# A change to a kernel

A Trainium2 kernel in Tile. Each change is traced through the code before it is run; then its result is given, and at the end why.

## The inputs

From the reference program:

~~~python
D_MODEL = 1024
BATCH = 1
SEQ = 1024
DEPTH = 1
PLE_DIM = 256
EPS = 1e-6
GMLP_WIDTH = 1024
GMLP_GROUPS = 4
GMLP_GROUP_DIM = GMLP_WIDTH // GMLP_GROUPS
GMLP_CHUNK = 128
HGRN_HEADS = 8
HGRN_KEY_DIM = 128
HGRN_VAL_DIM = 128
HGRN_FORGET_WIDTH = HGRN_HEADS * HGRN_KEY_DIM
HGRN_WIDTH = HGRN_HEADS * HGRN_VAL_DIM
HGRN_CHUNK = 32
COL_SIZES = (GMLP_WIDTH, GMLP_WIDTH, GMLP_WIDTH, HGRN_FORGET_WIDTH, HGRN_FORGET_WIDTH, HGRN_WIDTH, HGRN_WIDTH, D_MODEL, D_MODEL)
IN_COLS = sum(COL_SIZES)
SPLIT_POINTS = tuple(int(c) for c in np.cumsum(COL_SIZES)[:-1])
kernel_name = "hybrid_gmlp_hgrn2_gated_block"
_first_inputs = setup_inputs
_narrow_inputs = setup_inputs
~~~

The reference program's inputs, by name, type and shape:

~~~text
x: float32 [1, 1024, 1024]
p: float32 [1, 1, 1024, 256]
w_in: float32 [1, 1024, 9216]
gmlp_ln_g: float32 [1, 1024]
gmlp_ln_b: float32 [1, 1024]
gmlp_w_s: float32 [1, 4, 128, 128]
gmlp_b_s: float32 [1, 4, 128]
hgrn_lb_logits: float32 [2, 1024]
hgrn_norm_g: float32 [1, 8, 128]
w_branch_a: float32 [1, 1024, 1024]
w_branch_b: float32 [1, 1024, 1024]
w_out: float32 [1, 1024, 1024]
g_pre: float32 [1, 1024]
g_post: float32 [1, 1024]
w_ple: float32 [1, 256, 1024]
w_ple_gate: float32 [1, 1024, 1024]
b_ple_gate: float32 [1, 1024]
g_ple: float32 [1, 1024]
~~~

## The kernel

This version passes the check below. Parts that the changes do not touch are left out, as marked.

~~~python
from contextlib import ExitStack
import concourse.bass as bass
import concourse.tile as tile
from concourse import mybir
from concourse.masks import make_identity
from concourse._compat import with_exitstack
F32 = mybir.dt.float32
F32R = mybir.dt.float32r
I32 = mybir.dt.int32
U8 = mybir.dt.uint8
AF = mybir.ActivationFunctionType
ALU = mybir.AluOpType
AX = mybir.AxisListType
P = 128
T = 1024
D = 1024
NK = D // P
NT = T // P
NH = 8
RAWS = 3
UNITS = 4
QS = 7
KS = 5
WARM = 4
EPS = 1e-6
QSCALE = 128.0 ** -0.5
COL_U, COL_V, COL_ZA, COL_Q, COL_F, COL_I, COL_ZB, COL_AA, COL_AB = range(0, 9 * 1024, 1024)
@with_exitstack
def hybrid_block(
    ctx: ExitStack,
    tc: tile.TileContext,
    x: bass.AP,
    p: bass.AP,
    w_in: bass.AP,
    gmlp_ln_g: bass.AP,
    gmlp_ln_b: bass.AP,
    gmlp_w_s: bass.AP,
    gmlp_b_s: bass.AP,
    hgrn_lb_logits: bass.AP,
    hgrn_norm_g: bass.AP,
    w_branch_a: bass.AP,
    w_branch_b: bass.AP,
    w_out: bass.AP,
    g_pre: bass.AP,
    g_post: bass.AP,
    w_ple: bass.AP,
    w_ple_gate: bass.AP,
    b_ple_gate: bass.AP,
    g_ple: bass.AP,
    out: bass.AP,
):
    nc = tc.nc
    x, p, w_in, out = x[0], p[0, 0], w_in[0], out[0]
    w_branch_a, w_branch_b, w_out = w_branch_a[0], w_branch_b[0], w_out[0]
    w_ple, w_ple_gate, gmlp_w_s = w_ple[0], w_ple_gate[0], gmlp_w_s[0]
    def pool(name, **kw):
        stack = ExitStack()
        return stack, stack.enter_context(tc.tile_pool(name=name, **kw))
    base = ctx.enter_context(tc.tile_pool(name="base", bufs=1))
    dram = ctx.enter_context(tc.tile_pool(name="dram", bufs=1, space=bass.MemoryType.DRAM))
    psd = ctx.enter_context(tc.tile_pool(name="psd", bufs=4, space=bass.MemoryType.PSUM))
    pss = ctx.enter_context(tc.tile_pool(name="pss", bufs=4, space=bass.MemoryType.PSUM))
    wst, wp = pool("wp", bufs=2)
    b_sp = [dram.tile([P, T], F32, name=f"b_sp{j}") for j in range(8)]
    ga_sp = [dram.tile([P, T], F32, name=f"ga_sp{j}") for j in range(8)]
    bf_sp = [dram.tile([P, 2, T], F32, name=f"bf_sp{j}") for j in range(4)]
    v_sp = [dram.tile([P, 8, P], F32, name=f"v_sp{j}") for j in range(8)]
    f_sp = [dram.tile([P, T], F32, name=f"f_sp{j}") for j in range(8)]
    q_sp = [dram.tile([P, T], F32, name=f"q_sp{j}") for j in range(8)]
    u_sp = [dram.tile([P, T], F32, name=f"u_sp{j}") for j in range(8)]
    vn_sp = [dram.tile([P, 8, 256], F32, name=f"vn_sp{j}") for j in range(4)]
    af_sp = {n: dram.tile([P, 4, 512], F32, name=f"af_{n}") for n in ("b11", "b21", "b22", "t1", "t2", "t3", "t4")}
    ma_sp = [dram.tile([P, T], F32, name=f"ma_sp{j}") for j in range(8)]
    wT_sp = dram.tile([P, 4, P], F32, name="wT_sp")
    badd_sp = dram.tile([P, 8, P], F32, name="badd_sp")
    wo_sp = {n: dram.tile([P, 4, 512], F32, name=f"wo_{n}") for n in ("t1", "t2", "t3", "t4")}
    e_sp = [dram.tile([P, 2, D], F32, name=f"e_sp{t}") for t in range(NT // 2)]
    gb_sp = [dram.tile([P, T], F32, name=f"gb_sp{j}") for j in range(8)]
    ident = base.tile([P, P], F32, name="ident")
    cst, cp = pool("consts", bufs=1)
    sst, sp = pool("setup", bufs=1)
    warm = sp.tile([P, 512], F32, name="warm")
    nc.vector.memset(warm, 0.0)
    tiny = base.tile([P, 1], F32, name="tiny")
    nc.vector.memset(tiny, 0.0)
    nc.scalar.activation(out=tiny, in_=tiny, func=AF.Exp)
    rows_g = sp.tile([8, P], F32, name="rows_g")
    nc.sync.dma_start(out=rows_g, in_=g_pre.rearrange("o (k c) -> (o k) c", c=P))
    make_identity(nc, ident)
    def small():
        return pss.tile([P, 512], F32, tag="small", name="small")
    for _ in range(WARM):
        wps = small()
        nc.tensor.matmul(out=wps, lhsT=warm[:, 0:P], rhs=warm, start=True, stop=True)
    def transpose(o, i):
        n = i.shape[0]
        nc.tensor.transpose(out=o, in_=i, identity=ident[:n, :n])
    def rsqrt(pl, v, n, tag):
        y = pl.tile([P, n], F32, tag=f"{tag}y", name=f"{tag}y")
        a = pl.tile([P, n], F32, tag=f"{tag}a", name=f"{tag}a")
        vh = pl.tile([P, n], F32, tag=f"{tag}v", name=f"{tag}v")
        nc.vector.tensor_scalar(out=y.bitcast(I32), in0=v.bitcast(I32), scalar1=-0.5,
                                scalar2=float(0x5F3759DF), op0=ALU.mult, op1=ALU.add)
        nc.vector.tensor_scalar(out=vh, in0=v, scalar1=-0.5, scalar2=None, op0=ALU.mult)
        for _ in range(3):
            if n == 1:
                nc.vector.scalar_tensor_tensor(out=a, in0=y, scalar=y[:, 0:1], in1=vh, op0=ALU.mult, op1=ALU.mult)
            else:
                nc.vector.tensor_tensor(out=a, in0=y, in1=y, op=ALU.mult)
                nc.vector.tensor_tensor(out=a, in0=a, in1=vh, op=ALU.mult)
            nc.vector.scalar_tensor_tensor(out=y, in0=a, scalar=1.5, in1=y, op0=ALU.add, op1=ALU.mult)
        return y
    def rms_scale(pl, ssq, n, width, tag):
        v = pl.tile([P, n], F32, tag=f"{tag}m", name=f"{tag}m")
        nc.vector.tensor_scalar(out=v, in0=ssq, scalar1=1.0 / width, scalar2=EPS, op0=ALU.mult, op1=ALU.add)
        return rsqrt(pl, v, n, tag)
    def split(hi, lo, src):
        nc.scalar.copy(out=hi, in_=src)
        nc.vector.tensor_tensor(out=lo, in0=src, in1=hi.bitcast(F32), op=ALU.subtract)
    def split_dve(hi, lo, src):
        nc.vector.tensor_copy(out=hi, in_=src)
        nc.vector.tensor_tensor(out=lo, in0=src, in1=hi.bitcast(F32), op=ALU.subtract)
    def weight_load(src):
        raw = wp.tile([P, NK, P], F32, tag="raw", name="raw", bufs=RAWS)
        nc.sync.dma_start(out=raw, in_=src.rearrange("(k p) c -> p k c", p=P))
        return raw
    def unit(k):
        return [wp.tile([P, 512], F32R, tag=n, name=n, bufs=UNITS).rearrange("p (k c) -> p k c", k=k)
                for n in ("hi", "lo")]
    def weight_split(raw, splitter):
        parts = []
        for kh in range(2):
            parts.append(unit(4))
            splitter(*parts[-1], raw[:, 4 * kh:4 * kh + 4, :])
        return (lambda k: parts[k // 4][0][:, k % 4, :]), (lambda k: parts[k // 4][1][:, k % 4, :])
    def weights(src):
        return weight_split(weight_load(src), split)
    def accumulate(ps, w, act, parts):
        wh, wl = w
        xh, xl = act
        for k in range(NK):
            steps = [(wh, xl), (wh, xh), (wl, xh)]
            for i, (wt, a) in enumerate(steps):
                for c0, n in parts:
                    nc.tensor.matmul(out=ps[c0 // 512][:, c0 % 512:c0 % 512 + n], lhsT=wt(k), rhs=a(k, c0, n),
                                     start=(k == 0 and i == 0), stop=(k == NK - 1 and i == 2))
    def sum_t1(eng, t1, b11, b12):
        eng.tensor_tensor(out=t1, in0=b12, in1=b11, op=ALU.subtract)
    def sum_t3(eng, t3, b12, b22):
        eng.tensor_tensor(out=t3, in0=b22, in1=b12, op=ALU.subtract)
    def sum_t24(eng, t2, t4, b21, b22, t1):
        eng.tensor_tensor(out=t2, in0=b22, in1=t1, op=ALU.subtract)
        eng.tensor_tensor(out=t4, in0=b21, in1=t2, op=ALU.subtract)
    def big():
        return psd.tile([P, 512], F32, tag="big", name="big")
    def dense_tile():
        return big(), big()
    def wide_load(w, kh, c0, pl=None, tag="raw"):
        raw = (pl or wp).tile([P, 4, 256], F32, tag=tag, name=tag, bufs=RAWS)
        nc.sync.dma_start(out=raw, in_=w[kh * 512:(kh + 1) * 512, c0:c0 + 256].rearrange("(k p) c -> p k c", p=P))
        return raw
    def units_of(a, splitter):
        parts = []
        for k in (0, 2):
            parts.append(unit(2))
            splitter(*parts[-1], a[:, k:k + 2, :])
        return lambda k: tuple(x_[:, k % 2, :] for x_ in parts[k // 2])
    def token_tile(o, lhs, rhs, first, last, **kw):
        (ah, al), (hi, lo) = lhs, rhs
        nc.tensor.matmul(out=o, lhsT=al, rhs=hi, start=first, stop=False, **kw)
        nc.tensor.matmul(out=o, lhsT=ah, rhs=lo, start=False, stop=False, **kw)
        nc.tensor.matmul(out=o, lhsT=ah, rhs=hi, start=False, stop=last, **kw)
    def cols(w, c0, j):
        return w[:, c0 + j * P:c0 + (j + 1) * P]
    xa, xp = pool("xa", bufs=1, side="right")
    def slot(pl, tag, shape, name):
        return [pl.tile(shape, F32R, tag=f"{tag}{n}", name=f"{name}{n}") for n in "hl"]
    xb, xq = pool("xb", bufs=1, side="right")
    blk = {(i, j): slot(xp, f"x{i}{j}", [P, 4, 512], f"h{i}{j}") for i in range(2) for j in range(2)}
    def h_part(n):
        return lambda k, c0, w: blk[k // 4, c0 // 512][n][:, k % 4, c0 % 512:c0 % 512 + w]
    hT = h_part(0), h_part(1)
    col = cp.tile([P, 32], F32, name="col")
    lb = cp.tile([P, NH], F32, name="lb")
    qg = cp.tile([P, NH], F32, name="qg")
    mu_r = cp.tile([P, 8], F32, name="mu_r")
    rv = cp.tile([P, 8], F32, name="rv")
    oml = cp.tile([P, NH], F32, name="oml")
    ones = cp.tile([P, P], F32, name="ones")
    mask0 = cp.tile([P, 8, 16], U8, name="mask0")
    masks = {(H, d): cp.tile([P, 64 * (4 - d)], U8, name=f"mask{H}_{d}") for H in (2, 8) for d in (1, 2, 3)}
    dmask = cp.tile([P, 8, 32], U8, name="dmask")
    pins = xq.tile([P, NT, 256], F32, tag="t1h", name="pins")
    wple = [sp.tile([P, 2, D], F32R, name=f"wple{n}") for n in "hl"]
    p_ready = []
    for tp in range(4):
        nc.sync.dma_start(out=pins[:, 2 * tp:2 * tp + 2, :],
                          in_=p[tp * 256:(tp + 1) * 256, :].rearrange("(t p) c -> p t c", p=P))
        if tp % 3 == 0:
            s = slice(tp // 3 * 512, tp // 3 * 512 + 512)
            raw = wp.tile([P, 2, 512], F32, tag="raw", name="raw", bufs=RAWS)
            nc.sync.dma_start(out=raw, in_=w_ple[:, s].rearrange("(k p) c -> p k c", p=P))
            split(*(a[:, :, s] for a in wple), raw)
        pt = small()
        for t in range(2):
            for k in range(2):
                transpose(pt[:, (2 * t + k) * P:(2 * t + k + 1) * P], pins[:, 2 * tp + t, k * P:(k + 1) * P])
        p_ready.append(unit(4))
        split(*p_ready[-1], pt.rearrange("p (k t) -> p k t", k=4))
    def embedding(h, tp):
        ph, pl = p_ready[tp]
        ev = xq.tile([P, 2, 512], F32, tag=("t2h", "t2l")[tp % 2], name="ev")
        s = slice(h * 512, (h + 1) * 512)
        for t in range(2):
            pe = big()
            for k in range(2):
                for i, (w, a) in enumerate(((wple[0], pl), (wple[1], ph), (wple[0], ph))):
                    nc.tensor.matmul(out=pe, lhsT=a[:, 2 * t + k, :], rhs=w[:, k, s], start=(k == 0 and i == 0),
                                     stop=(k == 1 and i == 2))
            nc.scalar.copy(out=ev[:, t, :], in_=pe)
        nc.sync.dma_start(out=e_sp[tp][:, :, s], in_=ev)
    xts = [sp.tile([P, D], F32, name=f"xt{t}") for t in range(NT)]
    g_col = cp.tile([P, 8], F32, name="g_col")
    pc = small()
    transpose(pc[:, 0:8], rows_g)
    nc.vector.tensor_copy(out=g_col, in_=pc[:, 0:8])
    first = []
    for quarter in range(4):
        ts = (2 * quarter, 2 * quarter + 1)
        for t in ts:
            nc.sync.dma_start(out=xts[t], in_=x[t * P:(t + 1) * P, :])
        for tp in range(2):
            embedding(quarter // 2, 2 * (quarter % 2) + tp)
        if quarter < 2:
            raw = wide_load(w_in, quarter, COL_I)
        ssq = sp.tile([P, 2], F32, name=f"ssq{quarter}")
        for i, t in enumerate(ts):
            sq = sp.tile([P, D], F32, tag="sq", name="sq")
            nc.scalar.activation(out=sq, in_=xts[t], func=AF.Square, accum_out=ssq[:, i:i + 1])
        r = rms_scale(sp, ssq, 2, D, "pre")
        for i, t in enumerate(ts):
            nc.vector.tensor_scalar(out=xts[t], in0=xts[t], scalar1=r[:, i:i + 1], scalar2=None, op0=ALU.mult)
        if quarter < 2:
            first.append(units_of(raw, split))
        q0 = quarter * 256
        for kp in range(NK // 2):
            pt = small()
            for i in range(2):
                for t in ts:
                    transpose(pt[:, i * 256 + (t % 2) * P:i * 256 + (t % 2 + 1) * P], xts[t][:, (2 * kp + i) * P:(2 * kp + i + 1) * P])
            for i in range(2):
                k = 2 * kp + i
                hi, lo = (a(k, q0, 256) for a in hT)
                src = pt[:, i * 256:(i + 1) * 256]
                nc.scalar.activation(out=hi, in_=src, func=AF.Copy, scale=g_col[:, k:k + 1])
                nc.vector.scalar_tensor_tensor(out=lo, in0=src, scalar=g_col[:, k:k + 1], in1=hi.bitcast(F32),
                                               op0=ALU.mult, op1=ALU.subtract)
    sst.close()
    kst, kp = pool("masks", bufs=1, side="right")
    rows = kp.tile([32, P], F32, name="rows")
    nc.sync.dma_start(out=rows[0:16, :], in_=hgrn_lb_logits.rearrange("l (h d) -> (l h) d", d=P))
    nc.sync.dma_start(out=rows[16:24, :], in_=hgrn_norm_g[0])
    nc.sync.dma_start(out=rows[24:32, :], in_=gmlp_ln_g.rearrange("o (j c) -> (o j) c", c=P))
    pc = small()
    transpose(pc[:, 0:32], rows)
    nc.vector.tensor_copy(out=col, in_=pc[:, 0:32])
    mx = kp.tile([P, NH], F32, name="mx")
    e0 = kp.tile([P, NH], F32, name="e0")
    e1 = kp.tile([P, NH], F32, name="e1")
    nc.vector.tensor_tensor(out=mx, in0=col[:, 0:8], in1=col[:, 8:16], op=ALU.max)
    nc.vector.tensor_tensor(out=e0, in0=col[:, 0:8], in1=mx, op=ALU.subtract)
    nc.vector.tensor_tensor(out=e1, in0=col[:, 8:16], in1=mx, op=ALU.subtract)
    nc.scalar.activation(out=e0, in_=e0, func=AF.Exp)
    nc.scalar.activation(out=e1, in_=e1, func=AF.Exp)
    nc.vector.tensor_tensor(out=e1, in0=e1, in1=e0, op=ALU.add)
    nc.vector.reciprocal(out=e1, in_=e1)
    nc.vector.tensor_tensor(out=lb, in0=e0, in1=e1, op=ALU.mult)
    nc.vector.tensor_scalar(out=oml, in0=lb, scalar1=-1.0, scalar2=1.0, op0=ALU.mult, op1=ALU.add)
    norm_g = col[:, 16:24]
    nc.vector.tensor_scalar(out=qg, in0=norm_g, scalar1=QSCALE, scalar2=None, op0=ALU.mult)
    ln_g = col[:, 24:32]
    nc.gpsimd.memset(ones, 1.0)
    def folded(n, w, name):
        return kp.tile([P, 4 * n, w], F32, tag=f"{name}m", name=f"{name}m"), kp.tile([P, n, w], F32, tag=f"{name}f", name=f"{name}f")
    def fold(m, f, dst):
        g = m.rearrange("p (g n) w -> p g n w", g=4)
        nc.gpsimd.tensor_tensor(out=f, in0=g[:, 0], in1=g[:, 1], op=ALU.add)
        for k in (2, 3):
            nc.gpsimd.tensor_tensor(out=f, in0=f, in1=g[:, k], op=ALU.add)
        nc.gpsimd.tensor_copy(out=dst, in_=f.rearrange("p n w -> p (n w)").unsqueeze(1).broadcast_to([P, 8, f.shape[1] * f.shape[2]]))
    m, f = folded(16, 1, "sub")
    nc.gpsimd.memset(m, 1.0)
    nc.gpsimd.affine_select(out=m, in_=m, pattern=[[-2, 64], [0, 1]], compare_op=ALU.is_equal,
                            fill=0.0, base=0, channel_multiplier=1)
    fold(m, f, mask0)
    eye = kp.tile([P, 32], F32, name="eye")
    nc.gpsimd.tensor_tensor(out=eye, in0=ident[:, 0:32], in1=ident[:, 32:64], op=ALU.add)
    for k in (2, 3):
        nc.gpsimd.tensor_tensor(out=eye, in0=eye, in1=ident[:, 32 * k:32 * k + 32], op=ALU.add)
    nc.gpsimd.tensor_copy(out=dmask, in_=eye.unsqueeze(1).broadcast_to([P, 8, 32]))
    for H in (2, 8):
        ns = 32 // H
        for d in (1, 2, 3):
            m, f = folded(ns // 4, (4 - d) * H, f"q{d}")
            mv = m.rearrange("p b (j h) -> p b j h", h=H)
            nc.gpsimd.memset(m, 1.0)
            nc.gpsimd.affine_select(out=mv, in_=mv, pattern=[[-4 * H, ns], [-H, 4 - d], [0, H]],
                                    compare_op=ALU.is_ge, fill=0.0, base=0, channel_multiplier=1)
            nc.gpsimd.affine_select(out=mv, in_=mv, pattern=[[4 * H, ns], [H, 4 - d], [0, H]],
                                    compare_op=ALU.is_ge, fill=0.0, base=H - 1, channel_multiplier=-1)
            fold(m, f, masks[H, d].rearrange("p (c x) -> p c x", c=8))
    kst.close()
    def run(steps):
        for _ in steps:
            pass
    def hT_tile(k, t):
        return tuple(a(k, t * P, P) for a in hT)
    tst, tk = pool("tokens", bufs=1)
    stats = tk.tile([P, 8, 4, 6], F32, name="stats")
    def token_room():
        return tk.tile([P, 512], F32, tag="tq", name="tq", bufs=9)
    def to_heads(c0, g, r):
        h = c0 // P
        v = r.rearrange("p (t c) -> p t c", t=2)
        for i in range(2):
            nc.gpsimd.dma_start(out=v_sp[h + i][:, 2 * g:2 * g + 2, :], in_=v[:, :, i * P:(i + 1) * P])
    def to_norm(c0, g, r):
        j = c0 // 256
        v = r.rearrange("p (t c) -> p t c", t=2)
        for t in range(2):
            nc.vector.bn_stats(out=stats[:, 2 * g + t, j, :], in_=v[:, t, :])
        nc.gpsimd.dma_start(out=vn_sp[j][:, 2 * g:2 * g + 2, :], in_=v)
    def values(c0, g, ps):
        r = token_room()
        nc.scalar.copy(out=r, in_=ps)
        to_heads(c0, g, r)
    def token_first():
        for g in range(4):
            ps = big()
            for k in range(NK):
                for t in range(2):
                    token_tile(ps.rearrange("p (t c) -> p t c", t=2)[:, t, :], hT_tile(k, 2 * g + t), first[k // 4](k % 4),
                               k == 0 and t == 0, k == NK - 1 and t == 1)
            values(0, g, ps)
    def token_plain(w0, c0, sink):
        ps = [big() for _ in range(4)]
        for kh in range(2):
            w = units_of(wide_load(w_in, kh, w0 + c0), split)
            last = kh == 1
            for k, t in ([(k, t) for g in range(2) for k in range(4) for t in range(4 * g, 4 * g + 4)] if last else
                         [(k, t) for k in range(4) for t in range(NT)]):
                token_tile(ps[t // 2].rearrange("p (t c) -> p t c", t=2)[:, t % 2, :], hT_tile(4 * kh + k, t), w(k),
                           kh == 0 and k == 0 and t % 2 == 0, last and k == 3 and t % 2 == 1)
        for g in range(4):
            sink(c0, g, ps[g])
    def token_pair(w0, c0, b, sink):
        a = {}
        for i in range(2):
            for kh in range(2):
                a[kh, i] = wide_load(w_in, kh, w0 + c0 + 256 * i, *((wp, "raw"), (tk, "rawx"))[kh])
        def room(tag):
            return tk.tile([P, 4, 256], F32, tag=tag, name=tag)
        def combine(x_, y, op, o):
            nc.vector.tensor_tensor(out=o, in0=x_, in1=y, op=op)
            return o
        def prod(banks, wt, blk_, onto=False):
            w = units_of(wt, split)
            for g in range(2):
                for k in range(4):
                    for t in range(2):
                        tok = slice((2 * g + t) * P, (2 * g + t + 1) * P)
                        token_tile(banks[g].rearrange("p (t c) -> p t c", t=2)[:, t, :],
                                   tuple(x_[:, k, tok] for x_ in blk_), w(k), k == 0 and t == 0 and not onto,
                                   k == 3 and t == 1, skip_group_check=onto)
        def keep(banks):
            r = []
            for x_ in banks:
                r.append(token_room())
                nc.scalar.copy(out=r[-1], in_=x_)
            return r
        def result(i, half, banks, kept, own=False):
            for g in range(2):
                o = token_room() if own else kept[g]
                nc.vector.tensor_tensor(out=o, in0=banks[g], in1=kept[g], op=ALU.add)
                sink(c0 + 256 * i, 2 * half + g, o)
        chain, last = [big(), big()], [big(), big()]
        b5, b4 = [small(), small()], [small(), small()]
        prod(chain, a[0, 0], b["b11"])
        p1 = keep(chain)
        s1 = combine(a[0, 1], a[1, 1], ALU.add, room("S"))
        prod(last, a[1, 0], b["b21"])
        result(0, 0, last, p1)
        s2 = combine(s1, a[0, 0], ALU.subtract, room("S2"))
        prod(chain, s2, b["t2"], True)
        u2 = keep(chain)
        prod(b5, s1, b["t1"])
        s3 = combine(a[0, 0], a[0, 1], ALU.subtract, s1)
        prod(chain, s3, b["t3"], True)
        u3 = keep(chain)
        s4 = combine(a[1, 0], s2, ALU.subtract, s2)
        prod(b4, a[1, 1], b["t4"])
        result(1, 1, b5, u3, True)
        prod(b5, s4, b["b22"], True)
        result(1, 0, b4, u3)
        result(0, 1, b5, u2)
    t_blk = [slot(xq, f"t{i}", [P, 4, 512], f"t{i}") for i in range(3)]
    sust, su = pool("sums", bufs=1)
    def join_tile(tag="q", bufs=4):
        return su.tile([P, 512], F32, tag=tag, name=tag, bufs=bufs)
    t4 = []
    def join(b, k):
        o = join_tile()
        nc.vector.tensor_tensor(out=o, in0=b[0][:, k, :].bitcast(F32), in1=b[1][:, k, :].bitcast(F32), op=ALU.add)
        return o
    def sums(k):
        b12, t1 = join(blk[0, 1], k), join(blk[0, 0], k)
        nc.vector.tensor_tensor(out=t1, in0=b12, in1=t1, op=ALU.subtract)
        split(t_blk[0][0][:, k, :], t_blk[0][1][:, k, :], t1)
        t2 = join(blk[1, 1], k)
        nc.vector.tensor_tensor(out=b12, in0=t2, in1=b12, op=ALU.subtract)
        split(t_blk[2][0][:, k, :], t_blk[2][1][:, k, :], b12)
        nc.vector.tensor_tensor(out=t2, in0=t2, in1=t1, op=ALU.subtract)
        split(t_blk[1][0][:, k, :], t_blk[1][1][:, k, :], t2)
        t4.append(join_tile("t4", 4))
        b21 = join(blk[1, 0], k)
        nc.vector.tensor_tensor(out=t4[k], in0=b21, in1=t2, op=ALU.subtract)
    token_first()
    sums(0)
    sums(1)
    token_plain(COL_I, 256, values)
    sums(2)
    sums(3)
    t4_blk = slot(xp, "x01", [P, 4, 512], "t3")
    for k in range(4):
# ... lines 435 to 440 left out
    for k in range(4):
        top, low, t12, t34 = (wk.tile([P, 2, 512], F32, tag=n, name=n) for n in ("top", "low", "t12", "t34"))
# ... lines 443 to 449 left out
    def gelu_norm(c0, g, r):
        nc.scalar.activation(out=r, in_=r, func=AF.Gelu)
        to_norm(c0, g, r)
# ... lines 453 to 455 left out
    wT = kp.tile([P, 4, P], F32, name="wT")
    badd = kp.tile([P, 8, P], F32, name="badd")
    ws = kp.tile([P, 4, P], F32, name="ws")
# ... lines 459 to 466 left out
    lnb = kp.tile([1, D], F32, name="lnb")
    bs = kp.tile([1, 512], F32, name="bs")
    rs = kp.tile([1, 512], F32, name="rs")
# ... lines 470 to 487 left out
    mv = tk.tile([P, 8, 2], F32, name="mv")
    var = tk.tile([P, 8], F32, name="var")
# ... lines 490 to 496 left out
    def quarter_tile():
        return pp.tile([P, 512], F32, tag="q", name="q", bufs=QS)
    gst, gp = pool("hgrn", bufs=1)
    sc = gp.tile([P, 8, P], F32, name="sc")
    near = gp.tile([P, 8, 32], F32, name="near")
# ... lines 502 to 504 left out
    def load_head(h):
        r = []
        for tag, src in (("F", f_sp[h]), ("Q", q_sp[h])):
            r.append(gp.tile([P, T], F32, tag=tag, name=tag))
            nc.sync.dma_start(out=r[-1], in_=src)
        return r
    def head(h):
        F, Q = load_head(h)
        K = gp.tile([P, T], F32, tag="K", name="K")
        Qp = gp.tile([P, T], F32, tag="Qp", name="Qp")
# ... lines 515 to 518 left out
        early = gp.tile([P, 8, P], F32, tag="st", name="early").rearrange("p c d -> p (c d)")
# ... lines 520 to 532 left out
        def pair_level(l, G):
            H = 1 << l
# ... lines 535 to 555 left out
            Gn = gp.tile([P, n], F32, tag=f"G{l}", name=f"G{l}") if l else early[:, 512:1024]
# ... lines 557 to 559 left out
        def quad_level(H, G, then=None):
# ... lines 561 to 564 left out
            X = gp.tile([P, n, 6, H], F32, tag="X", name="X")
            W = gp.tile([P, n, 2], F32, tag="W", name="W")
            Gn = gp.tile([P, n], F32, tag=f"Gq{H}", name=f"Gq{H}")
            def g(j, w=1):
                return gv[:, :, j:j + w].broadcast_to([P, n, H]) if w == 1 else \
                    gv[:, :, j:j + w].unsqueeze(3).broadcast_to([P, n, w, H])
# ... lines 571 to 604 left out
        G = yield from pair_level(0, F)
        V = gp.tile([P, 8, P], F32, tag="F", name="V")
        nc.sync.dma_start(out=V, in_=v_sp[h])
        def near_in():
            for b in range(4):
                rows = slice(32 * b, 32 * b + 32)
                nc.scalar.copy(out=sc[rows, :, 32 * b:32 * b + 32], in_=near[rows])
        G = yield from quad_level(2, G)
        G = yield from quad_level(8, G, near_in)
        G = yield from pair_level(5, G)
        G = yield from pair_level(6, G)
        Kt = gp.tile([P, 8, P], F32, tag="Q", name="Kt")
# ... lines 617 to 623 left out
        st = gp.tile([P, 8, P], F32, tag="st", name="st")
# ... lines 625 to 634 left out
        oN = gp.tile([P, 8, P], F32, tag="X", name="oN")
        ossq = gp.tile([P, 8], F32, tag="ossq", name="ossq")
# ... lines 637 to 657 left out
        def finish():
            z = gp.tile([P, T], F32, tag="st", name="z")
            for g in range(2):
                nc.scalar.activation(out=z[:, g * 512:(g + 1) * 512], in_=pt[g], func=AF.Copy, scale=qg[:, h:h + 1])
            nc.gpsimd.dma_start(out=b_sp[h], in_=z)
        pending.append(finish)
    def row_halves(w):
        return w.rearrange("(two k p) c -> two p k c", two=2, p=P)
    def row_parity(w):
        return w.rearrange("(k two p) c -> two p k c", two=2, p=P)
    def product(o, a, b, onto=False):
        wh, wl = unit(4)
        split(wh, wl, a)
        for k in range(4):
            for i, (w, x_) in enumerate(((wh, b[1]), (wh, b[0]), (wl, b[0]))):
                nc.tensor.matmul(out=o, lhsT=w[:, k, :], rhs=x_[:, k, :], start=(k == 0 and i == 0 and not onto),
                                 stop=(k == 3 and i == 2), skip_group_check=onto)
    def combine(x_, y, op, o):
        nc.vector.tensor_tensor(out=o, in0=x_, in1=y, op=op)
        return o
    def pair(a11, a21, a12, a22, b, post, out=None, mid=None, bank=big, pl=None):
        chain, b4, b5, last = (bank() for _ in range(4))
        pl = pl or pp
        def sum_tile(tag):
            return pl.tile([P, 4, P], F32, tag=tag, name=tag, bufs=1)
        def kept_tile():
            return pl.tile([P, 512], F32, tag="k", name="k", bufs=KS)
        def keep(src):
            o = kept_tile()
            nc.scalar.copy(out=o, in_=src)
            return o
        def result(i, half, x_, y, room):
            o = out(i, half) if out else room
            nc.vector.tensor_tensor(out=o, in0=x_, in1=y, op=ALU.add)
            post(i, half, o, o)
# ... lines 693 to 728 left out
    def weight_pair(w, c0, b, post, **kw):
        yield from weight_product(pair_load(w, c0), b, post, **kw)
    def pair_load(w, c0, pl=None):
        return [half_load(half, c0, pl) for half in w]
    def half_load(half, c0, pl=None):
        r = (pl.tile([P, 4, 256], F32, tag="raw2", name="raw2", bufs=4) if pl else
             wp.tile([P, 4, 256], F32, tag="raw", name="raw", bufs=RAWS))
        nc.sync.dma_start(out=r, in_=half[:, :, c0:c0 + 256])
        return r
    def loads_of_two(w, c0):
        r = [], []
        for half in w:
            for i in range(2):
                r[i].append(half_load(half, c0 + 256 * i, dp))
            yield r
    def weight_product(r, b, post, **kw):
        return pair(r[0][:, :, 0:P], r[0][:, :, P:2 * P], r[1][:, :, 0:P], r[1][:, :, P:2 * P], b, post, **kw)
    def both(one, two):
        for _ in zip(one, two):
            pass
        run(one)
        run(two)
    def at(tag):
        return (xp if tag[0] == "x" else xq), tag
    def fill(tag, src, shape, name):
        b = slot(*at(tag), shape, name)
        n = shape[1] // 2
        for k in (0, n):
            raw = wp.tile([P, n, shape[2]], F32, tag="raw", name="raw", bufs=RAWS)
            nc.sync.dma_start(out=raw, in_=src[:, k:k + n, :])
            split(*(a[:, k:k + n, :] for a in b), raw)
        return b
# ... lines 761 to 763 left out
    def reload(src, half):
        o = quarter_tile()
        nc.sync.dma_start(out=o, in_=src[:, half * 512:(half + 1) * 512])
        return o
    def stored(dst, half, q):
        nc.gpsimd.dma_start(out=dst[:, half * 512:(half + 1) * 512], in_=q)
    def projection(kind, jp, r=None, **kw):
        def forget(i, half, q, src):
            h = 2 * jp + i
            nc.scalar.activation(out=q, in_=src, func=AF.Sigmoid)
            nc.scalar.activation(out=q, in_=q, func=AF.Identity, scale=oml[:, h:h + 1], bias=lb[:, h:h + 1])
            stored(f_sp[h], half, q)
        def query(i, half, q, src):
            nc.scalar.activation(out=q, in_=src, func=AF.Silu)
            stored(q_sp[2 * jp + i], half, q)
        def gate_of(dst):
            def post(i, half, q, src):
                nc.scalar.activation(out=q, in_=src, func=AF.Sigmoid)
                stored(dst[2 * jp + i], half, q)
            return post
        def unit_u(i, half, q, src):
            nc.scalar.activation(out=q, in_=src, func=AF.Gelu)
            stored(u_sp[2 * jp + i], half, q)
        def mix_b(i, half, q, src):
            nc.scalar.activation(out=q, in_=src, func=AF.Silu)
            nc.vector.tensor_tensor(out=q, in0=q, in1=reload(b_sp[2 * jp + i], half), op=ALU.mult)
            nc.gpsimd.dma_start(out=bf_sp[jp][:, i, half * 512:(half + 1) * 512], in_=q)
        ya = {}
        def spill(n, t):
            nc.gpsimd.dma_start(out=af_sp[n][:, jp, :], in_=t)
# ... lines 794 to 823 left out
        if kind == "ZA":
            wT_j, badd_j = (pp.tile(shape, F32, tag=n, name=n) for n, shape in (("wTj", [P, P]), ("baddj", [P, 2, P])))
# ... lines 826 to 831 left out
    def all_heads():
        for h in range(NH):
            yield from head(h)
        while pending:
            pending.pop()()
        yield
# ... lines 838 to 855 left out
    def branch_a(jp, r, **kw):
        def post(i, half, q, src):
            j = 2 * jp + i
            nc.vector.tensor_tensor(out=q, in0=src, in1=reload(ga_sp[j], half), op=ALU.mult)
            stored(ma_sp[j], half, q)
        return weight_product(r, a_blocks, post, **kw)
# ... lines 862 to 866 left out
    mt = [mp.tile([P, 2, 8, 256], F32, name=f"merged{i}") for i in range(2)]
    def merged(j, half):
        return mt[half][:, :, j, :]
    def pairs_of(a):
        return a.rearrange("p (q t) -> p q t", q=2)
    first = weight_load(cols(w_branch_b, 0, 0))
    B = [fill(tag, bf_sp[k], [P, 2, T], f"B{k}") for k, tag in enumerate(("x00", "x01", "t1", "t0"))]
    wo = row_halves(w_out)
    o_blocks = {}
    def B_part(n):
        return lambda k, c0, w: B[k // 2][n][:, k % 2, c0:c0 + w]
    for j in range(8):
        py = dense_tile()
# ... lines 880 to 891 left out
    def rest_of_blocks():
        for n, tag, src in (("t1", "x00", wo_sp["t1"]), ("t3", "x01", wo_sp["t3"]),
                            ("b21", "t1", wo[1][:, :, 0:512]), ("b22", "t0", wo[1][:, :, 512:1024])):
            o_blocks[n] = fill(tag, src, [P, 4, 512], f"wo_{n}")
# ... lines 896 to 898 left out
    def sum_squares(src, tag):
        s2 = op.tile([P, 2], F32, tag=f"{tag}2", name=f"{tag}2", bufs=2)
        ssq = op.tile([P, 1], F32, tag=f"{tag}1", name=f"{tag}1", bufs=2)
        for h in range(2):
            sq = quarter_tile()
            nc.scalar.activation(out=sq, in_=src[:, h * 512:(h + 1) * 512], func=AF.Square, accum_out=s2[:, h:h + 1])
        nc.vector.tensor_tensor(out=ssq, in0=s2[:, 0:1], in1=s2[:, 1:2], op=ALU.add)
        return ssq
    def x1_norm(t):
        xt = [reload(x[t * P:(t + 1) * P, :], half) for half in range(2)]
        r = rms_scale(op, sum_squares(x1[t], "po"), 1, D, "post")
        for half in range(2):
            s = x1[t][:, half * 512:(half + 1) * 512]
            nc.vector.scalar_tensor_tensor(out=s, in0=s, scalar=r[:, 0:1], in1=gpo[half], op0=ALU.mult, op1=ALU.mult)
            nc.vector.tensor_tensor(out=s, in0=s, in1=xt[half], op=ALU.add)
    def x1T(t):
        tag = ("x01h", "x01l", "t1h", "t1l")[t % 4]
        parts = at(tag)[0].tile([P, 2, 8, P], F32R, tag=tag, name="x1T")
        for g in range(2):
            pt = small()
            for i in range(4):
                k = 4 * g + i
                transpose(pt[:, i * P:(i + 1) * P], x1[t][:, k * P:(k + 1) * P])
            split(*(parts[:, n, 4 * g:4 * g + 4, :] for n in range(2)), pt.rearrange("p (k t) -> p k t", k=4))
        return parts
    for tp in range(4):
        m = mt[tp // 2][:, tp % 2, :, :]
        run(pair(m[:, 0:4, 0:P], m[:, 0:4, P:2 * P], m[:, 4:8, 0:P], m[:, 4:8, P:2 * P], o_blocks,
                 lambda i, half, q, src: None,
                 lambda i, half: x1[2 * tp + i][:, half * 512:(half + 1) * 512],
                 None if tp else rest_of_blocks))
        if tp == 3:
            wg = []
            for k, tag in enumerate(("t2", "x10", "x11", "x00")):
                wg.append(fill(tag, w_ple_gate[2 * k * P:(2 * k + 2) * P, :].rearrange("(k p) c -> p k c", p=P),
                               [P, 2, D], f"wg{k}"))
                if k == 0:
                    xT = [x1T(0)]
        if tp:
            for i in range(2):
                x1_norm(2 * tp - 2 + i)
    gpl, bbc = ([pp.tile([P, 512], F32, tag="k", name="k", bufs=KS) for _ in range(2)] for _ in range(2))
    for h in range(2):
# ... lines 942 to 944 left out
    def gate(parts, t, pieces):
        ps = dense_tile() if len(pieces) == 2 else None
        out = []
        for c0, n in pieces:
            o = ps[c0 // 512] if ps is not None else small()[:, 0:n]
            for k in range(NK):
                wh, wl = (a[:, k % 2, c0:c0 + n] for a in wg[k // 2])
                nc.tensor.matmul(out=o, lhsT=parts[:, 1, k, :], rhs=wh, start=(k == 0), stop=False)
                nc.tensor.matmul(out=o, lhsT=parts[:, 0, k, :], rhs=wl, start=False, stop=False)
                nc.tensor.matmul(out=o, lhsT=parts[:, 0, k, :], rhs=wh, start=False, stop=(k == NK - 1))
            out.append(o)
        return out
    xT.append(x1T(1))
    for t in range(NT):
# ... lines 959 to 964 left out
        e, gt = (wp.tile([P, D], F32, tag="raw", name="gt", bufs=RAWS) for _ in range(2))
        nc.sync.dma_start(out=e, in_=e_sp[t // 2][:, t % 2, :])
        s2 = op.tile([P, 3], F32, tag="pl2", name="pl2", bufs=2)
        ssq = op.tile([P, 1], F32, tag="pl1", name="pl1", bufs=2)
# ... lines 969 to 990 left out
_INS = ['x', 'p', 'w_in', 'gmlp_ln_g', 'gmlp_ln_b', 'gmlp_w_s', 'gmlp_b_s', 'hgrn_lb_logits', 'hgrn_norm_g',
        'w_branch_a', 'w_branch_b', 'w_out', 'g_pre', 'g_post', 'w_ple', 'w_ple_gate', 'b_ple_gate', 'g_ple']
_OUTS = [((1, 1024, 1024), 'float32')]
def kernel(**inputs):
# ... lines 995 to 1001 left out
    for name in _INS:
        a = _np.ascontiguousarray(inputs[name])
        arrays[f"in_{name}_dram"] = a
        args.append(nc.dram_tensor(f"in_{name}_dram", a.shape, _mybir.dt.from_np(a.dtype), kind="ExternalInput").ap())
    for i, (shape, dtype) in enumerate(_OUTS):
        dt = _mybir.dt.from_np(_np.dtype(dtype))
        args.append(nc.dram_tensor(f"out_{i}_dram", shape, dt, kind="ExternalOutput").ap())
# ... lines 1009 to 1013 left out
~~~

## The check

Each version is built for the chip and then run in the instruction-level simulator with its race detector on. The run must end, and the outputs must be finite and agree with the reference within bounds. A version can fail by a data race, a semaphore race, a deadlock, NaN or inf, wrong values, a read of memory that it has not written, or a refusal by the build. The simulator fills memory that was never written with NaN and refuses most reads of bytes that still belong to an earlier tile. Tile gives a tile its slot at its first write; tiles of one tag take their slots in the order in which the code first writes them, while other ready work may be reordered; a deadlock over slots is found when the kernel is built.

## Change 1, to the kernel above

~~~diff
--- before.py
+++ after.py
@@ -21,7 +21,7 @@
 UNITS = 4
 QS = 7
 KS = 5
-WARM = 4
+WARM = 3
 EPS = 1e-6
 QSCALE = 128.0 ** -0.5
 COL_U, COL_V, COL_ZA, COL_Q, COL_F, COL_I, COL_ZB, COL_AA, COL_AB = range(0, 9 * 1024, 1024)
@@ -201,6 +201,7 @@
             raw = wp.tile([P, 2, 512], F32, tag="raw", name="raw", bufs=RAWS)
             nc.sync.dma_start(out=raw, in_=w_ple[:, s].rearrange("(k p) c -> p k c", p=P))
             split(*(a[:, :, s] for a in wple), raw)
+    def prepare(tp):
         pt = small()
         for t in range(2):
             for k in range(2):
@@ -230,6 +231,8 @@
         for t in ts:
             nc.sync.dma_start(out=xts[t], in_=x[t * P:(t + 1) * P, :])
         for tp in range(2):
+            if quarter < 2:
+                prepare(2 * quarter + tp)
             embedding(quarter // 2, 2 * (quarter % 2) + tp)
         if quarter < 2:
             raw = wide_load(w_in, quarter, COL_I)
~~~

### Trace

1. The diff, in order.
 - `WARM = 4` becomes 3: one fewer `small()` tile (pool `pss`, tag "small", 4 banks) and one fewer warm-up matmul.
 - `def prepare(tp):` now wraps the transposes of `pins`, the `unit(4)` append to `p_ready` and its split (tags "small", "hi", "lo"). The loop over `tp` keeps only the loads and the `wple` split.
 - In the quarter loop, `if quarter < 2: prepare(2 * quarter + tp)` precedes `embedding(...)`.

2. Warm-up. Each of the three matmuls writes a fresh "small" tile with `start=True, stop=True` from `warm`, which `memset` filled. Nothing reads them. The next "small" tile takes the fourth bank, and later ones reuse released banks. The following transposes write the columns that are read, so no result relies on the fourth warm-up.

3. Names and indices. Calls run quarter 0: prepare(0), embedding(0,0), prepare(1), embedding(0,1). Quarter 1: prepare(2), embedding(0,2), prepare(3), embedding(0,3). Quarters 2 and 3 call embedding(1,0) to embedding(1,3) without prepare. `p_ready[tp]` therefore exists by name at every read, with the right index. `wple` is written for both halves (tp 0 and tp 3) before the quarter loop. `pins` has all four loads before it too. The transpose of a [128,128] slice is as before: pt columns 0 to 511, one bank.

4. Slots of "hi" and "lo". `unit` uses `bufs=UNITS`, four slots per tag. Does the moved preparation alter the order of first writes? Before: p0, p1, p2, p3, then from `first.append(units_of(raw, split))` in quarters 0 and 1 the four tiles F0a, F0b, F1a, F1b. After: p0, p1, F0a, F0b, p2, p3, F1a, F1b.

5. Last readers, from the code. p0 is read by embedding(0,0) and, in quarter 2, by embedding(1,0). p1 is read by embedding(0,1) and by embedding(1,1), also quarter 2. F0a and F0b are read by `first[k // 4](k % 4)` in `token_first`, after the quarter loop. So p0, p1, F0a, F0b fill four slots and none is released in quarter 0 or 1.

6. The old order, traced for comparison. F0a is the fifth tile and needs p0 released, which happens after embedding(1,0). That embedding reads p0, `wple` and a "big" tile, and nothing in it needs F0a. The split of F0a can simply be held while ready work goes ahead, and its readers come in `token_first`. F0b follows p1, and F1a, F1b follow p2 and p3 after quarter 3's embeddings. The wait ends.

7. The new order. p2 is the fifth tile; its first write is `nc.scalar.copy(out=hi, in_=src)` in prepare(2). It needs a slot from p0, p1, F0a or F0b. Can embedding(1,0) be pulled ahead of p2, as ready work, to release p0?

8. embedding(1,0) begins with `pe = big()`. The "big" tiles come in code order: two each for embedding(0,0), (0,1), (0,2), (0,3), then (1,0). Tiles of one tag are first written in code order, so embedding(1,0)'s first matmul must follow the first matmul of embedding(0,2). That one is `lhsT=a[:, 2 * t + k, :]` with a = pl of `p_ready[2]`, which does not exist until p2 is written. The `ev` tile is ordered too: tag "t2h", `bufs=1`, serves (0,0), (0,2), (1,0) in that order, though p0's last readers, the matmuls, do not write it.

9. The cycle: p2's write waits for release of p0; p0's release waits for embedding(1,0); embedding(1,0) waits for embedding(0,2)'s tiles; embedding(0,2) waits for p2's write. The alternatives p1, via embedding(1,1), and F0a or F0b, via `token_first`, also lie behind "big" tiles later than embedding(0,2). Every release route passes through p2.

10. Could F0a and F0b take their slots after p2 and dodge this? They share "hi" and "lo" with p2 and are written earlier in the code; their `raw` needs only a DMA into tag "raw" (3 slots, third tile after two `w_ple` pieces). They obtain their slots at once. Same-tag order rules out the escape.

11. The rest. The transposes of prepare(2) only fill a "small" bank and then hold it; that worsens pressure but creates no separate fault. Operands are unchanged in dtype, memory and engine, and no pool grows.

12. Weighing: indices, banks and the warm-up count hold up. The slot cycle through "hi", "lo" and "big" depends on no timing, and it should be met when the build allocates slots, before any simulated value. The forecast is a deadlock over slots.

Verdict before the run: it deadlocks (chance of passing: 4 in 100).

### Result

The version deadlocked.

~~~text
DeadlockException: Deadlock detected!
Tile hi_370 (needed by I-372, InstTensorCopy from kernel.py::118) is waiting for a slot of tag 'hi' (without tag= or offset=, a tile's tag is its name) of pool 'wp' (bufs=4); all of that tag's slots are held by hi_245, hi_272, hi_319, hi_323.
Tile raw_1319 (needed by I-1320, InstDMACopy from kernel.py::160) is waiting for a slot of tag 'raw' (without tag= or offset=, a tile's tag is its name) of pool 'wp' (bufs=3); all of that tag's slots are held by raw_1042, raw_1148, raw_419.
If the tiles on a line above must be live at the same time, raise bufs= for their tag or give some of them another tag.
  line 1012, in kernel: with _tile.TileContext(nc) as tc:
~~~

## Trying a fix

Steps 7 to 9 found this: `hi_370` is p2's tile, and holders `hi_245`, `hi_272`, `hi_319`, `hi_323` are p0, p1, F0a, F0b. One repair is to write p2 and p3 before F0a and F0b; delaying quarter 0's split keeps `prepare` where the change put it.

~~~diff
--- before.py
+++ after.py
@@ -236,5 +236,5 @@
             embedding(quarter // 2, 2 * (quarter % 2) + tp)
         if quarter < 2:
-            raw = wide_load(w_in, quarter, COL_I)
+            first.append(wide_load(w_in, quarter, COL_I))
         ssq = sp.tile([P, 2], F32, name=f"ssq{quarter}")
         for i, t in enumerate(ts):
@@ -244,6 +244,6 @@
         for i, t in enumerate(ts):
             nc.vector.tensor_scalar(out=xts[t], in0=xts[t], scalar1=r[:, i:i + 1], scalar2=None, op0=ALU.mult)
-        if quarter < 2:
-            first.append(units_of(raw, split))
+        if quarter == 1:
+            first = [units_of(raw, split) for raw in first]
         q0 = quarter * 256
         for kp in range(NK // 2):
~~~

The first writes of "hi" and "lo" return to p0 to p3, then F0a, F0b, F1a, F1b. The weight units then wait only for embeddings of quarters 2 and 3, which need none of them. The new risk is raw tiles held longer: two weight tiles occupy two of three "raw" slots, and both `w_ple` pieces are released by their own splits. The order of `first` is unchanged, so the remaining risk is small. Chance of passing: 93 in 100.

The patched version passed the check.

The run confirms that writing p0 to p3 before the weight units cures the fault; the patched version was not run on a chip. Raising `UNITS` or giving some of the tiles another tag, as the message suggests, was not tried. The two edits work together and were not tested apart. Both `prepare` calls of quarter 1 and `WARM = 3` stay. Given up is splitting quarter 0's weights in quarter 0, though in the kernel before the change that split also waited for `embedding(1, 0)` of quarter 2. No other printed place needs mending.

## Why change 1 failed

Tiles of one tag are first written in code order, and a waiting tile needs a slot whose last use does not depend on it. The order of first writes is stated in the check's description. Before the change, all four preparations stood ahead of the weight units, so p0 to p3 took the four slots and F0a, F0b, F1a and F1b each waited for an embedding that needed no weight unit. The change put F0a and F0b ahead of p2, so p2 waited for a slot whose every holder had its last use behind `embedding(0, 2)`, which reads p2.

On a chip. The build stops while the instructions are being ordered, so no program exists and nothing reaches a chip.

The trace in hindsight. The forecast was right. Step 8 decided it, with steps 4, 5 and 7: p2 is the fifth "hi" tile while four are live. The message confirms four holders of "hi" and bufs=4, which settles the question of step 10: the four slots were taken before p2 could be written. The "raw" line was not forecast and is likely a consequence. The reduction to `WARM = 3` stands in the patched version, which bears out step 2. No step rested on left-out lines.

To carry over. When preparation that writes tiles of a bounded tag is moved later, list that tag's first writes in the new order. Then check that some live holder can be released without work that waits for the waiting tile, whether through its data or through any tag's order.
